# A change to a kernel

A Trainium2 kernel in Tile. Each change is traced through the code before it is run; then its result is given, and at the end why.

## The inputs

From the reference program:

~~~python
D_MODEL = 1024
BATCH = 1
SEQ = 1024
DEPTH = 1
MEM_LEN = 256
M_HEADS = 4
M_DQK = 128
M_DV = 256
CHUNK = 128
CONV_K = 4
D_HEADS = 8
D_HD = 64
D_DV = 2 * D_HD
Q_BLOCK = 128
C_HEADS = 4
C_DQK = 128
C_DV = 256
D_FF = 4 * D_MODEL
N_BRANCH = 3
EPS = 1e-6
M_QK_W = M_HEADS * M_DQK
M_V_W = M_HEADS * M_DV
D_Q_W = D_HEADS * 2 * D_HD
D_V_W = D_HEADS * D_DV
C_Q_W = C_HEADS * C_DQK
C_V_W = C_HEADS * C_DV
IN_SPLIT_SIZES = (M_QK_W, M_QK_W, M_V_W, M_HEADS, M_HEADS, M_V_W, D_Q_W, D_Q_W, D_V_W, C_Q_W)
IN_COLS = sum(IN_SPLIT_SIZES)
kernel_name = 'hybrid_mlstm_diffattn_memxattn_block'
_drawn_inputs = setup_inputs
def setup_inputs(seed: int = 0) -> dict:
    key = jax.random.key(seed)
    ks = iter(jax.random.split(key, 40))
    def nrm(shape, scale):
        return scale * jax.random.normal(next(ks), shape, jnp.float32)
    def gain(shape):
        return 1.0 + nrm(shape, 0.02)
    L = DEPTH
    return {
        'x': nrm((BATCH, SEQ, D_MODEL), 1.0),
        'mem': nrm((BATCH, MEM_LEN, D_MODEL), 1.0),
        'norm_mix_g': gain((L, D_MODEL)),
        'w_in': nrm((L, D_MODEL, IN_COLS), D_MODEL ** -0.5),
        'b_igate': nrm((L, M_HEADS), 0.1),
        'b_fgate': jnp.linspace(3.0, 6.0, M_HEADS, dtype=jnp.float32)[None, :] + nrm((L, M_HEADS), 0.1),
        'conv_w': nrm((L, CONV_K, 2 * M_QK_W), CONV_K ** -0.5),
        'conv_b': nrm((L, 2 * M_QK_W), 0.02),
        'm_norm_g': gain((L, M_V_W)),
        'dq_norm_g': gain((L, D_HD)),
        'dk_norm_g': gain((L, D_HD)),
        'lam_q1': nrm((L, D_HD), 0.1),
        'lam_k1': nrm((L, D_HD), 0.1),
        'lam_q2': nrm((L, D_HD), 0.1),
        'lam_k2': nrm((L, D_HD), 0.1),
        'subln_g': gain((L, D_DV)),
        'cq_norm_g': gain((L, C_DQK)),
        'ck_norm_g': gain((L, C_DQK)),
        'mem_norm_g': gain((L, D_MODEL)),
        'w_mem_kv': nrm((L, D_MODEL, C_Q_W + C_V_W), D_MODEL ** -0.5),
        'w_gate': nrm((L, D_MODEL, N_BRANCH * D_MODEL), D_MODEL ** -0.5),
        'b_gate': nrm((L, N_BRANCH * D_MODEL), 0.02),
        'w_proj_m': nrm((L, M_V_W, D_MODEL), M_V_W ** -0.5),
        'w_proj_d': nrm((L, D_V_W, D_MODEL), D_V_W ** -0.5),
        'w_proj_c': nrm((L, C_V_W, D_MODEL), C_V_W ** -0.5),
        'w_out': nrm((L, D_MODEL, D_MODEL), D_MODEL ** -0.5),
        'norm_mlp_g': gain((L, D_MODEL)),
        'w_up': nrm((L, D_MODEL, D_FF), D_MODEL ** -0.5),
        'w_down': nrm((L, D_FF, D_MODEL), D_FF ** -0.5),
    }
def setup_inputs(seed=0):
    import zlib
    import numpy as np
    out = dict(_drawn_inputs(seed))
    spreads = {}
    factors = {'norm_mix_g': 2.979,
     'b_igate': 64.0,
     'conv_b': 61.391,
     'm_norm_g': 46.861,
     'dq_norm_g': 6.212,
     'dk_norm_g': 6.11,
     'lam_k2': 3.673,
     'subln_g': 34.201,
     'cq_norm_g': 8.0,
     'ck_norm_g': 8.0,
     'mem_norm_g': 8.0,
     'b_gate': 8.0,
     'norm_mlp_g': 8.98}
    for name, (base, spread) in spreads.items():
        noise = np.random.default_rng([zlib.crc32(name.encode()), seed]).standard_normal(out[name].shape)
        drawn = base * np.exp(spread * noise) if base else spread * noise
        out[name] = __import__('jax').numpy.asarray(drawn.astype(out[name].dtype))
    for name, factor in factors.items():
        out[name] = (out[name] * factor).astype(out[name].dtype)
    return out
~~~

## The kernel

This version passes the check below. Parts that the changes do not touch are left out, as marked.

~~~python
import math
from contextlib import ExitStack
import numpy as np
import concourse.bass as bass
import concourse.tile as tile
from concourse import mybir
from concourse.masks import make_identity
F32 = mybir.dt.float32
F32R = mybir.dt.float32r
AF = mybir.ActivationFunctionType
ALU = mybir.AluOpType
AX = mybir.AxisListType
PSUM = bass.MemoryType.PSUM
P = 128
D = 1024
S = 1024
NT = 8
NK = 8
# ... lines 19 to 21 left out
R_MIX, R_MEM, R_MLP, R_MN, R_CB, R_CW, R_BG = 0, 8, 16, 24, 32, 40, 72
# ... lines 23 to 28 left out
    def tile(self, shape, dt, tag, name):
        return self.pools[int(tag[-1])].tile(shape, dt, tag=tag, name=name)
# ... lines 31 to 33 left out
    def tile(self, *a, **k):
        self.i += 1
        return self.pools[self.i % len(self.pools)].tile(*a, **k)
# ... lines 37 to 44 left out
class Layer:
# ... lines 46 to 49 left out
    def name(self, s):
        self.n += 1
        return f"{s}_{self.n}"
    pinned = False
    nmm, kmm = 0, 2
    def pin(self, ins):
        if self.pinned:
# ... lines 57 to 59 left out
    def transpose(self, out, x):
        self.pin(self.nc.tensor.transpose(out, x, self.ident))
# ... lines 62 to 65 left out
    def split2(self, hi, lo, src):
        self.A.copy(hi, src)
        self.V.tensor_sub(lo, src, f32(hi))
    def split(self, hi, lo, src, scale=None):
        nc = self.nc
        if scale is None:
            nc.scalar.copy(hi, src)
            nc.vector.tensor_sub(lo, src, f32(hi))
        else:
            nc.scalar.activation(hi, src, AF.Copy, scale=scale)
            nc.vector.scalar_tensor_tensor(out=lo, in0=src, scalar=scale, in1=f32(hi), op0=ALU.mult, op1=ALU.subtract)
    def mm3(self, out, l, r, first, last):
        mm = self.mm
        mm(out, l[0], r[0], start=first, stop=False)
        mm(out, l[0], r[1], start=False, stop=False)
        mm(out, l[1], r[0], start=False, stop=last)
    def rsqrt_mean(self, r, ss, width, n):
        g = self.nc.gpsimd
        g.tensor_scalar(r, ss, 1.0 / width, EPS, op0=ALU.mult, op1=ALU.add)
        g.tensor_tensor(out=r, in0=r, in1=self.mhalf[:, 0:n], op=ALU.pow)
    def load_w(self, src, n, kper):
        nc = self.nc
        nk = src.shape[1]
        out = []
        for k0 in range(0, nk, kper):
            raw = self.rp.tile([P, kper * n], F32, tag="raw", name=self.name("raw"))
            nc.sync.dma_start(raw.rearrange("p (k n) -> p k n", k=kper), src[:, k0 : k0 + kper, :])
            t = self.wp.tile([P, 2, kper * n], F32R, tag="w", name=self.name("w"))
            self.split(t[:, 0], t[:, 1], raw)
            for i in range(kper):
                out.append((t[:, 0, i * n : (i + 1) * n], t[:, 1, i * n : (i + 1) * n]))
        return out
    def mm_tile(self, n=512):
        self.nmm = (self.nmm + 1) % self.kmm
        return self.pmm.tile([P, 512], F32, tag=f"mm{self.nmm}", name=self.name("mm"))[:, 0:n]
    def tp_tile(self):
        return self.ptp.tile([P, 512], F32, tag="tp", name=self.name("tp"))
    def sc_tile(self):
        return self.psc.tile([P, 1024], F32, tag="sc", name=self.name("sc"))
    def tok_major(self, w, t, n):
        ps = self.mm_tile(n)
        for k in range(NK):
            self.mm3(
                ps,
                (self.hT[:, k, 0, t * P : (t + 1) * P], self.hT[:, k, 1, t * P : (t + 1) * P]),
                w[k],
                k == 0,
                k == NK - 1,
            )
        return ps
    def feat_major(self, w, m, hf, x):
        ps = self.mm_tile()
        s = slice(hf * 512, (hf + 1) * 512)
        for k in range(len(w)):
            self.mm3(
                ps,
                (w[k][0][:, m * P : (m + 1) * P], w[k][1][:, m * P : (m + 1) * P]),
                (x(k, 0)[:, s], x(k, 1)[:, s]),
                k == 0,
                k == len(w) - 1,
            )
        return ps
    def consts(self, tmp):
        nc, cp, a = self.nc, self.cp, self.a
        self.ident = cp.tile([P, P], F32, name="ident")
        make_identity(nc, self.ident)
        self.mhalf = cp.tile([P, 32], F32, name="mhalf")
        nc.gpsimd.memset(self.mhalf, -0.5)
        raw = tmp.tile([P, P], F32, name="vraw")
        nc.vector.memset(raw, 0.0)
        nc.sync.dma_start(raw[0:R_END, :], a["vecs"])
        ps = self.tp_tile()
        nc.tensor.transpose(ps[:, 0:P], raw, self.ident)
        self.vec = cp.tile([P, P], F32, name="vec")
        nc.vector.tensor_copy(self.vec, ps[:, 0:P])
        v = self.vec
        self.dv = cp.tile([P, 48], F32, name="dv")
        d = self.dv
        nc.vector.tensor_scalar_mul(d[:, 0:24], v[:, R_BG : R_BG + 24], 0.5)
        self.bg = d[:, 0:24]
        nc.vector.tensor_scalar_mul(d[:, 24:32], v[:, R_MN : R_MN + 8], 0.5)
        self.gmn = d[:, 24:32]
        nc.vector.tensor_scalar_mul(d[:, 32:33], v[:, R_SUB : R_SUB + 1], 1.0 - LAM_INIT)
        self.gsub = d[:, 32:33]
        nc.vector.scalar_tensor_tensor(
            out=d[:, 33:34], in0=v[:, R_CQ : R_CQ + 1], scalar=128.0**-0.5, in1=v[:, R_CK : R_CK + 1],
            op0=ALU.mult, op1=ALU.mult,
        )
        self.gc = d[:, 33:34]
        nc.vector.scalar_tensor_tensor(
            out=d[:, 34:35], in0=v[:, R_DQ : R_DQ + 1], scalar=64.0**-0.5, in1=v[:, R_DK : R_DK + 1],
            op0=ALU.mult, op1=ALU.mult,
        )
        self.gd = d[:, 34:35]
        lv = tmp.tile([P, 256], F32, name="lamv")
        nc.sync.dma_start(lv, a["lamv"].partition_broadcast(P))
        pr = tmp.tile([P, 128], F32, name="lamp")
        l4 = lv.rearrange("p (a b) -> p a b", a=4)
        nc.vector.tensor_mul(pr[:, 0:64], l4[:, 0], l4[:, 1])
        nc.vector.tensor_mul(pr[:, 64:128], l4[:, 2], l4[:, 3])
        nc.vector.tensor_reduce(d[:, 35:37], pr.rearrange("p (a b) -> p a b", a=2), axis=AX.X, op=ALU.add)
        nc.scalar.activation(d[:, 35:37], d[:, 35:37], AF.Exp)
# ... lines 168 to 258 stand in the diff
        nc, a = self.nc, self.a
        V = nc.vector
        self.pinned = True
        w = self.load_w(a["wcq"], 512, 2)
        Q, pr, pT = {}, {}, {}
        def stream():
            for t in range(NT):
                ps = self.mm_tile()
                for k in range(NK):
                    s = slice(t * P, (t + 1) * P)
                    self.mm3(ps, (self.hT[:, k, 0, s], self.hT[:, k, 1, s]), w[k], k == 0, k == NK - 1)
                    if k < NK - 1:
                        yield
                qr = pool.tile([P, 512], F32, tag="qr", name=self.name("cqr"))
                nc.scalar.copy(qr, ps)
                scr = pool.tile([P, 512], F32, tag="cscr", name=self.name("cscr"))
                nc.scalar.activation(scr, ps, AF.Square)
                r4 = pool.tile([P, 4], F32, tag="cr4", name=self.name("cr4"))
                V.tensor_reduce(r4, scr.rearrange("p (h d) -> p h d", h=4), axis=AX.X, op=ALU.add)
                self.rsqrt_mean(r4, r4, 128, 4)
                Q[t] = [qr, r4]
                yield
            for _ in range(32):
                next(self.gates)
                yield
        def turn(t):
            pt = self.tp_tile()
            for h in range(4):
                self.transpose(pt[:, h * P : (h + 1) * P], Q[t][0][:, h * P : (h + 1) * P])
            qT = pool.tile([P, 2, 512], F32R, tag="cqT", name=self.name("cqT"))
            self.split(qT[:, 0], qT[:, 1], pt, self.gc)
            Q[t].append(qT)
        def scores(t):
            _, r4, qT = Q[t]
            sc = self.sc_tile()
            for h in range(4):
                self.mm3(
                    sc[:, h * 256 : (h + 1) * 256], (qT[:, 0, h * P : (h + 1) * P], qT[:, 1, h * P : (h + 1) * P]),
                    (self.mkT[:, h, 0], self.mkT[:, h, 1]), True, True,
                )
            mx = pool.tile([P, 12], F32, tag="cmx", name=self.name("cmx"))
            V.tensor_reduce(mx[:, 0:4], sc.rearrange("p (h m) -> p h m", h=4), axis=AX.X, op=ALU.max)
            V.scalar_tensor_tensor(out=mx[:, 4:8], in0=mx[:, 0:4], scalar=-1.0, in1=r4, op0=ALU.mult, op1=ALU.mult)
            pe = pool.tile([P, D], F32, tag="cpe", name=self.name("cpe"))
            for h in range(4):
                s = slice(h * 256, (h + 1) * 256)
                nc.scalar.activation(
                    pe[:, s], sc[:, s], AF.Exp, bias=mx[:, 4 + h : 5 + h], scale=r4[:, h : h + 1],
                    accum_out=mx[:, 8 + h : 9 + h],
                )
            V.reciprocal(mx[:, 8:12], mx[:, 8:12])
            for h in range(4):
                s = slice(h * 256, (h + 1) * 256)
                V.tensor_scalar_mul(pe[:, s], pe[:, s], mx[:, 8 + h : 9 + h])
            pr[t] = pe
        def ptr(hf, h, j):
            pt = self.tp_tile()
            for i in range(4):
                c = h * 256 + j * P
                self.transpose(pt[:, i * P : (i + 1) * P], pr[hf * 4 + i][:, c : c + P])
            t = pool.tile([P, 2, 512], F32R, tag="cpT", name=self.name("cpT"))
            self.split(t[:, 0], t[:, 1], pt)
            pT[hf, h, j] = t
        def values(hf, h, v):
            c = h * 256 + v * P
            ps = self.sc_tile()[:, 0:512]
            for j in range(2):
                self.mm3(
                    ps, (self.mv[:, j, 0, c : c + P], self.mv[:, j, 1, c : c + P]),
                    (pT[hf, h, j][:, 0], pT[hf, h, j][:, 1]), j == 0, j == 1,
                )
            y = pool.tile([P, 512], F32, tag="y", name=self.name("yc"))
            if v == 0:
                nc.scalar.copy(y, ps)
            else:
                V.tensor_copy(y, ps)
            self.store_y(2, h * 2 + v, hf, y)
        items = []
        add = lambda p, f, *x: items.append((p, lambda: f(*x)))
        for t in range(NT):
            add(8 * t + 12, turn, t)
            add(8 * t + 15, scores, t)
        for hf in range(2):
            for h in range(4):
# ... lines 343 to 345 left out
                add(b + 5, values, hf, h, 0)
                add(b + 5, values, hf, h, 1)
        self.weave(stream(), items)
        self.pinned = False
    def gate_load(self):
        n = self.gate_n
        if n == 12 * NK:
            return
        g, k = divmod(n, NK)
        if k % 2 == 0:
            self.graw = self.grp.tile([P, 512], F32, tag="raw", name=self.name("raw"))
            self.nc.sync.dma_start(self.graw.rearrange("p (k n) -> p k n", k=2), self.a["wgate"][g][:, k : k + 2, :])
        t = self.gwp.tile([P, 2, 256], F32R, tag="w", name=self.name("w"))
        self.split(t[:, 0], t[:, 1], self.graw[:, k % 2 * 256 : k % 2 * 256 + 256])
        self.gw.append((t[:, 0], t[:, 1]))
        self.gate_n = n + 1
    def gate_steps(self, runs):
# ... lines 363 to 365 left out
        for run in runs:
            for r in range(run):
                while self.gate_n < (g + 1) * NK:
                    self.gate_load()
                w = self.gw[g * NK : g * NK + NK]
                for q in range(4):
                    m, hf = divmod(q, 2)
                    ft = g * 2 + m
                    s = slice(hf * 512, (hf + 1) * 512)
                    c = slice(m * P, (m + 1) * P)
                    ps = self.mm_tile()
                    for k in range(NK):
                        self.mm3(ps, (w[k][0][:, c], w[k][1][:, c]), (self.hT[:, k, 0, s], self.hT[:, k, 1, s]), k == 0, k == NK - 1)
                        if q >= 2 and k % 2 and r < run - 1:
                            self.gate_load()
                        self.gdone = (g * 4 + q) * NK + k + 1
                        if k < NK - 1:
                            yield
                    t = self.gpool.tile([P, 512], F32, tag="gt", name=self.name("gt"))
                    nc.scalar.activation(t, ps, AF.Tanh, bias=self.bg[:, ft : ft + 1], scale=0.5)
                    nc.sync.dma_start(self.gdr[ft, :, s], t)
                    yield
                g += 1
    def weave(self, stream, items):
        items = sorted(items, key=lambda i: i[0])
        pos = 0
        for _ in stream:
# ... lines 393 to 395 left out
        for _, f in items:
            f()
    def m_gates(self, pool, gi, gf):
# ... lines 399 to 403 left out
        ps = self.tp_tile()
# ... lines 405 to 410 left out
        nc.scalar.activation(e, e, AF.Exp, scale=-1.0)
# ... lines 412 to 445 left out
        nc.scalar.activation(wi, g, AF.Exp, bias=mp[:, 0:1], scale=-1.0)
        V.tensor_add(b, b, g)
        nc.scalar.activation(b, b, AF.Exp, scale=-1.0)
# ... lines 449 to 461 left out
    def m_gates2(self, pool):
        W = 32
        ps2 = self.tp_tile()
        for j, t in enumerate(self.bwa):
            self.pin(self.nc.tensor.transpose(ps2[:, j * W : (j + 1) * W], t, self.ident[0:W, 0:W]))
        self.gcol = pool.tile([P, 3 * W], F32, name="g_col")
        self.nc.vector.tensor_copy(self.gcol, ps2[:, 0 : 3 * W])
    def branch_m(self, pool, gp, tail):
# ... lines 470 to 472 left out
        self.pinned = True
# ... lines 474 to 481 left out
        wqk, wv, wo = ({} for _ in range(3))
        src = [(wv, 3, a["wmv3"], 264), (wqk, 3, a["wmqk"][3], 256), (wo, 3, a["wmo"][3], 256)]
        self.more = []
        def pieces():
            while src:
                d, hd, s, n = src.pop(0)
                d[hd] = []
                for k in range(0, NK, 2):
                    raw = self.rp.tile([P, 528], F32, tag="raw", name=self.name("raw"))
                    nc.sync.dma_start(raw[:, 0 : 2 * n].rearrange("p (k n) -> p k n", k=2), s[:, k : k + 2, :])
                    for i in range(2):
                        t = self.wp.tile([P, 2, 264], F32R, tag="w", name=self.name("w"))
                        self.split(t[:, 0, 0:n], t[:, 1, 0:n], raw[:, i * n : (i + 1) * n])
                        d[hd].append((t[:, 0, 0:n], t[:, 1, 0:n]))
                        yield
# ... lines 497 to 500 left out
        def v_tile(hd, t):
            w, n = wv[hd], 264 if hd == 3 else 256
            ps = self.mm_tile(n)
            for k in range(NK):
                s = slice(t * P, (t + 1) * P)
                self.mm3(ps, (self.hT[:, k, 0, s], self.hT[:, k, 1, s]), w[k], k == 0, k == NK - 1)
                if k < NK - 1:
                    yield
            v = va[t]
            self.split(v[:, 0, 0:256], v[:, 1, 0:256], ps[:, 0:256])
# ... lines 511 to 513 left out
            yield
        def f_tile(w, m, hf, use):
            ps = self.mm_tile()
            s, c = slice(hf * 512, (hf + 1) * 512), slice(m * P, (m + 1) * P)
            for k in range(NK):
                self.mm3(ps, (w[k][0][:, c], w[k][1][:, c]), (self.hT[:, k, 0, s], self.hT[:, k, 1, s]), k == 0, k == NK - 1)
                if k < NK - 1:
                    yield
            use(ps)
            yield
        def conv(hd, hf, j, ps):
# ... lines 525 to 530 left out
            nc.scalar.copy(x[:, 3:515], ps)
# ... lines 532 to 534 left out
            cw = lambda q: self.vec[:, R_CW + q * 8 + ft : R_CW + q * 8 + ft + 1]
            V.tensor_scalar(
                c, x[:, 3:515], cw(3), self.vec[:, R_CB + ft : R_CB + ft + 1], op0=ALU.mult, op1=ALU.add
# ... lines 538 to 541 left out
            nc.scalar.activation(th, c, AF.Tanh, scale=0.5)
# ... lines 543 to 547 left out
            if j == 0:
                self.split(t[:, 0], t[:, 1], c, qs)
            else:
                self.split(t[:, 0], t[:, 1], c)
        def inter(hd, hf):
# ... lines 553 to 560 left out
            self.split(qp[:, 0], qp[:, 1], wib, 0.25 * 128.0**-0.5)
            h["qp"] = qp
        def krows(hd, hf):
            h = H[hd, hf]
            k_ = h["cv"][1]
            pt = self.tp_tile()
            for i in range(4):
                self.transpose(pt[:, i * P : (i + 1) * P], k_[:, i * P : (i + 1) * P])
            ks = pool.tile([P, 2, 512], F32R, tag="ks", name=self.name("ks"))
            for i in range(4):
                s = slice(i * P, (i + 1) * P)
                r = W + hf * 16 + hd + i * 4
                self.split(ks[:, 0, s], ks[:, 1, s], pt[:, s], self.gcol[:, r : r + 1])
            h["ks"] = ks
        def decays(hd, hf):
# ... lines 576 to 585 left out
            for i in range(4):
                s = slice(i * P, (i + 1) * P)
# ... lines 588 to 590 left out
        def scores(hd, hf):
            h = H[hd, hf]
            qh, kh, ngb = h[0], h[1], h["ngb"]
            st = self.tp_tile()
            for i in range(4):
                s = slice(i * P, (i + 1) * P)
                self.mm3(st[:, s], (kh[:, 0, s], kh[:, 1, s]), (qh[:, 0, s], qh[:, 1, s]), True, True)
            V.tensor_mul(ngb, ngb, st)
            pT = pool.tile([P, 2, 512], F32R, tag="mpT", name=self.name("mpT"))
            self.split(pT[:, 0], pT[:, 1], ngb)
            h["pT"] = pT
        def chunk(hd, hf, i):
# ... lines 603 to 609 left out
            s = slice(i * P, (i + 1) * P)
            v = va[t]
            sc = self.sc_tile()
            num, up = sc[:, 0:258], sc[:, 512:770]
            C, Ch = H.get("C"), H.get("Ch")
            if t < NT - 1:
                self.mm3(up, (ks[:, 0, s], ks[:, 1, s]), (v[:, 0], v[:, 1]), True, True)
            self.mm3(num, (pT[:, 0, s], pT[:, 1, s]), (v[:, 0], v[:, 1]), True, t == 0)
            if t > 0:
                self.mm3(num, (qp[:, 0, s], qp[:, 1, s]), (Ch[:, 0], Ch[:, 1]), False, True)
            if t < NT - 1:
# ... lines 621 to 628 left out
                self.split(Ch[:, 0], Ch[:, 1], Cn)
# ... lines 630 to 634 left out
            nc.scalar.activation(hS[:, i], num[:, 0:256], AF.Copy, scale=den)
            scr = pool.tile([P, 256], F32, tag="mscr", name=self.name("mscr"))
            nc.scalar.activation(scr, hS[:, i], AF.Square, accum_out=ss[:, i : i + 1])
            if i == 3:
                self.rsqrt_mean(ss[:, 4:8], ss[:, 0:4], 256, 4)
        def final(hd, hf, m):
# ... lines 641 to 648 left out
            pt = self.tp_tile()
            for i in range(4):
                self.transpose(pt[:, i * P : (i + 1) * P], hS[:, i, m * P : (m + 1) * P])
            V.scalar_tensor_tensor(out=tho, in0=tho, scalar=1.0, in1=pt, op0=ALU.add, op1=ALU.mult)
            y = pool.tile([P, 512], F32, tag="y", name=self.name("ym"))
            f = hd * 2 + m
            nc.scalar.activation(y, tho, AF.Copy, scale=self.gmn[:, f : f + 1])
            self.store_y(0, f, hf, y)
        def ogate(hd, hf, ps):
            t_ = pool.tile([P, 512], F32, tag="tho", name=self.name("tho"))
            nc.scalar.activation(t_, ps, AF.Tanh, scale=0.5)
            H[hd, hf]["tho"].append(t_)
        filler = self.gates
        def stream():
            for t in range(NT):
                yield from v_tile(3, t)
            for n in range(8):
                hd, hf = heads[n // 2], n % 2
                H[hd, hf] = {"pre": [], "cv": [], "tho": []}
                for j in range(2):
                    yield from f_tile(wqk[hd], j, hf, lambda ps: conv(hd, hf, j, ps))
                if hd != 3:
                    for i in range(4):
                        yield from v_tile(hd, hf * 4 + i)
                for m in range(2):
                    yield from f_tile(wo[hd], m, hf, lambda ps: ogate(hd, hf, ps))
                if n == 0:
                    for _ in range(32):
                        next(filler)
                        yield
            for _ in range(tail * 32):
                next(filler)
                yield
        one = lambda: next(piece, None)
        def more(hd):
            src.extend([(wqk, hd, a["wmqk"][hd], 256), (wv, hd, a["wmv"][hd], 256), (wo, hd, a["wmo"][hd], 256)])
        items = []
        add = lambda p, f, *x: items.append((p, lambda: f(*x)))
# ... lines 687 to 694 left out
        add(96, src.append, (wqk, -1, None, 0)) if False else None
        for i, hd in enumerate((2, 1, 0)):
# ... lines 697 to 727 left out
        self.pinned = False
    def d_gemm(self, pool, kv, done):
# ... lines 730 to 732 left out
        def prep(raws, rr, vh):
# ... lines 734 to 736 left out
            def q_(c):
                lo = slice(64 - c * 64, 128 - c * 64)
                pt = self.other_tile()
                for i in range(4):
                    self.transpose(pt[:, i * P : (i + 1) * P], raws[i][:, c].rearrange("p a d -> p (a d)"))
                nc.scalar.activation(qT[:, c], pt, AF.Copy, scale=self.gd)
                V.scalar_tensor_tensor(
                    out=qT[lo, c], in0=pt[lo], scalar=self.gd[lo], in1=f32(qT[lo, c]), op0=ALU.mult, op1=ALU.subtract
# ... lines 745 to 749 left out
            def k_(c):
                pt = self.other_tile()
                for i in range(4):
                    self.transpose(pt[:, i * P : (i + 1) * P], raws[i][:, 2 + c].rearrange("p a d -> p (a d)"))
                nc.scalar.copy(kd[:, c], pt)
                V.tensor_sub(kl[:, c], pt, f32(kd[:, c]))
                if c == 0:
                    kv.append((qT, kd, kl, vh, rr))
            return [(4, lambda: q_(0)), (5, s_), (11, lambda: k_(0)), (19, lambda: q_(1)), (27, lambda: k_(1))]
        raw = {}
        def wload(hd, k):
            r = self.rp.tile([P, 768], F32, tag="raw", name=self.name("raw"))
# ... lines 762 to 764 left out
        def wsplit(hd, k, w):
            t = self.wp.tile([P, 2, 384], F32R, tag="w", name=self.name("w"))
            self.split(t[:, 0], t[:, 1], raw.pop((hd, k)))
# ... lines 768 to 771 left out
        for j in range(16):
            hd, hf = divmod(j, 2)
            if j == 0:
# ... lines 775 to 777 left out
                for k in range(NK):
# ... lines 779 to 783 left out
            for i in range(4):
                t = hf * 4 + i
                ps = self.mm_tile(384)
                for k in range(NK):
                    s = slice(t * P, (t + 1) * P)
                    self.mm3(ps, (self.hT[:, k, 0, s], self.hT[:, k, 1, s]), w[k], k == 0, k == NK - 1)
# ... lines 790 to 798 left out
                    while late and late[0][0] <= i * NK + k:
                        late.pop(0)[1]()
                    if k < NK - 1:
                        yield True
                rw = pool.tile([P, 4, 2, 64], F32, tag="draw", name=self.name("draw"))
                nc.scalar.copy(
                    rw, ps[:, 0:256].rearrange("p (a d) -> p a d", a=4).unsqueeze(2).broadcast_to([P, 4, 2, 64])
                )
                scr = pool.tile([P, 256], F32, tag="dscr", name=self.name("dscr"))
                nc.scalar.activation(scr, ps[:, 0:256], AF.Square)
                v = pool.tile([P, 2, P], F32R, tag="dv", name=self.name("dv"))
                self.split(v[:, 0], v[:, 1], ps[:, 256:384])
                vh.append(v)
                V.tensor_reduce(rr[:, i], scr.rearrange("p (a d) -> p a d", a=4), axis=AX.X, op=ALU.add)
                raws.append(rw)
                yield True
            rl = rr.rearrange("p a b -> p (a b)")
            self.rsqrt_mean(rl, rl, 64, 16)
            late = prep(raws, rr, vh)
            assert j < 4 or done[0] >= (j // 2 - 1) * 8
        for n in range(NK * 4):
            next(self.gates)
            while late and late[0][0] <= n:
                late.pop(0)[1]()
            yield True
    def branch_d(self, pool):
        nc = self.nc
        V = nc.vector
        self.pinned = True
        kv, done, oS, info = [], [0], {}, {}
        gemm = self.d_gemm(pool, kv, done)
        gates = self.gates
        NS = 64
        def fill(n):
            for _ in range(n):
                r = next(gemm, None)
                if r is None:
                    next(gates, None)
        def scores(s, c):
            hd, i8 = divmod(s, 8)
            hf, i = divmod(i8, 4)
            qT, rr = kv[hd * 2 + hf][0], kv[hd * 2 + hf][4]
            n = (i8 + 1) * P
            if c == 0:
                info[s] = [
                    [pool.tile([P, D], F32, tag=f"dpe{q}", name=self.name("dpe")) for q in range(2)],
# ... lines 845 to 847 left out
            sc = self.sc_tile()
            q_ = qT[:, c, i * P : (i + 1) * P]
            for h2 in range(hf + 1):
                w_ = 512 if h2 < hf else (i + 1) * P
                o = sc[:, h2 * 512 : h2 * 512 + w_]
                self.mm(o, q_, kv[hd * 2 + h2][1][:, c, 0:w_], start=True, stop=False)
                self.mm(o, q_, kv[hd * 2 + h2][2][:, c, 0:w_], start=False, stop=True)
            V.tensor_tensor_reduce(
                out=sc[:, 0:n], in0=sc[:, 0:n], in1=self.tmask[:, D - n : D], scale=1.0, scalar=-3.0e38,
                op0=ALU.add, op1=ALU.max, accum_out=t8[:, c : c + 1],
# ... lines 858 to 862 left out
            nc.scalar.activation(
                pe[c][:, 0:n], sc[:, 0:n], AF.Exp, bias=t8[:, 2 + c : 3 + c], scale=rr[:, i, c : c + 1],
                accum_out=t8[:, 4 + c : 5 + c],
# ... lines 866 to 876 left out
        def turn(s, h2):
# ... lines 878 to 881 left out
            pt = self.tp_tile()
            for j in range(nb):
                c0 = (h2 * 4 + j) * P
                self.transpose(pt[:, j * P : (j + 1) * P], info[s][0][0][:, c0 : c0 + P])
            aT = pool.tile([P, 2, 512], F32R, tag="daT", name=self.name("daT"))
            self.split(aT[:, 0, 0 : nb * P], aT[:, 1, 0 : nb * P], pt[:, 0 : nb * P])
            info[s].append(aT)
        def values(s):
            hd, i8 = divmod(s, 8)
            hf, i = divmod(i8, 4)
            t8 = info[s][1]
            po = self.po_tile()
            first = True
            for h2 in range(hf + 1):
                nb = 4 if h2 < hf else i + 1
                aT = info[s][2 + h2]
                v = kv[hd * 2 + h2][3]
                for j in range(nb):
                    s_ = slice(j * P, (j + 1) * P)
                    last = h2 == hf and j == nb - 1
                    self.mm(po[:, 0:256], aT[:, 0, s_], v[j].rearrange("p a d -> p (a d)"), start=first, stop=False)
                    self.mm(po[:, 0:128], aT[:, 1, s_], v[j][:, 0], start=False, stop=last)
                    first = False
            if i == 0:
                oS[s // 4] = pool.tile([P, 4, P], F32, tag="doS", name=self.name("doS"))
            o = oS[s // 4]
            nc.scalar.activation(o[:, i], po[:, 0:128], AF.Copy, scale=t8[:, 6:7])
            V.scalar_tensor_tensor(
                out=o[:, i], in0=po[:, 128:256], scalar=t8[:, 6:7], in1=o[:, i], op0=ALU.mult, op1=ALU.add
            )
            done[0] = s + 1
        def norm(hh, part):
            o = oS[hh]
            if part == 0:
                scr = pool.tile([P, 512], F32, tag="dscr2", name=self.name("dscr2"))
                nc.scalar.activation(scr, o.rearrange("p a d -> p (a d)"), AF.Square)
                so = pool.tile([P, 4], F32, tag="dso", name=self.name("dso"))
                V.tensor_reduce(so, scr.rearrange("p (a d) -> p a d", a=4), axis=AX.X, op=ALU.add)
                self.rsqrt_mean(so, so, 128, 4)
                info["so"] = so
            if part == 1:
                V.tensor_mul(o, o, info["so"].unsqueeze(2).broadcast_to([P, 4, P]))
            if part == 2:
                pt = self.tp_tile()
                for i in range(4):
                    self.transpose(pt[:, i * P : (i + 1) * P], o[:, i])
                y = pool.tile([P, 512], F32, tag="y", name=self.name("yd"))
                nc.scalar.activation(y, pt, AF.Copy, scale=self.gsub)
                self.store_y(1, hh // 2, hh % 2, y)
        fill(60)
        for s in range(NS + 4):
# ... lines 933 to 936 left out
            if 2 <= s < NS + 2:
                values(s - 2)
                if i == 3:
                    norm(hh, 0)
            if s < NS:
                fill(2)
            if s >= 6 and i == 2:
                norm(hh - 1, 2)
# ... lines 945 to 947 left out
            if s >= 6 and i == 1:
                norm(hh - 1, 1)
# ... lines 950 to 958 left out
        norm(15, 2)
        assert self.gdone <= 288
        while self.gdone < 288:
            next(gates)
        self.pinned = False
# ... lines 964 to 972 left out
    def wino_x(self, kp, load):
        b = load(kp)
        t = self.wino_t(b, self.nc.vector)
        xo = self.xop[kp].tile([P, 7, 2, 512], F32R, tag="xo", name=self.name("xo"))
        self.split(xo[:, 0:3, 0], xo[:, 0:3, 1], b[:, 1:4])
        self.split(xo[:, 3:7, 0], xo[:, 3:7, 1], t)
# ... lines 979 to 985 left out
    def wino_steps(self, srcs, wrp, wop, lead):
# ... lines 987 to 994 left out
        def wsp(n, split=self.split2, more=True):
            m = len(W)
            if m < len(srcs) and m <= n + lead:
                wo = wop.tile([P, 7, 2, P], F32R, tag="wo", name=self.name("wo"))
                split(wo[:, :, 0], wo[:, :, 1], raws[m][:, 1:8])
# ... lines 1000 to 1003 left out
    def wino(self, ws, load, use, first, parts):
        V, A = self.V, self.A
        self.pinned = True
        runs = [(0, (0, 1)), (1, (0, 1, 2, 3)), (0, (2, 3))] + [(u, (0, 1, 2, 3)) for u in range(2, len(ws))]
        raw, wsp, W = self.wino_steps([ws[u][:, kp] for u, kps in runs for kp in kps], self.wrp, self.wop, 3)
        X = {}
        raw()
        wsp(0, self.split)
        X[0] = self.wino_x(0, load)
        wsp(0, self.split)
        X[1] = self.wino_x(1, load)
        X[2] = self.wino_x(2, load)
        raw()
        wsp(0, self.split)
        tl = lambda n: self.ev.tile([P, 512], F32, tag=n, name=self.name(n))
        def combine(ms, psum):
            m1, m2, m6, m7, m4, m5, m3 = ms
            u2, c11, u3, c21 = m1, m2, m7, m4
            if psum:
                u2, c11, u3, c21 = (tl(n) for n in ("u2", "c11", "u3", "c21"))
                A.copy(u2, m1)
# ... lines 1025 to 1034 left out
        for r, (u, kps) in enumerate(runs):
            bank = lambda j: f"p{(7 * r + j + 4) % 8}"
            ps = [self.pw.tile([P, 512], F32, tag=bank(j), name=self.name(f"p{j}")) for j in range(7)]
            for kp in kps:
                n += 1
                if n == 2:
                    X[3] = self.wino_x(3, load)
                w, x = W[n], X[kp]
                for j, (l, q) in enumerate(self.PROD):
                    self.mm3(ps[j], (w[:, l, 0], w[:, l, 1]), (x[:, q, 0], x[:, q, 1]), kp == kps[0], kp == kps[-1])
                    if (r, kp, j) in ((0, 1, 1), (1, 1, 6), (1, 2, 6), (1, 3, 3)):
                        first(bank(7))
                if kp != kps[-1]:
                    wsp(n)
                    for f in todo.pop(n, []):
                        next(f)
            if r == 0:
                part = parts()
                for t, m in zip(part, ps):
                    A.copy(t, m)
                wsp(n)
            elif r == 2:
# ... lines 1057 to 1059 left out
                def whole():
                    c = combine(part, False)
                    yield
                    yield from use(0, c)
                next(late)
                g = whole()
                todo.update({n + 1: [late], n + 3: [g], n + 5: [g], n + 8: [g]})
            else:
# ... lines 1068 to 1072 left out
                else:
                    for f in todo.pop(n, []):
                        next(f)
                    next(g)
                    todo.setdefault(n + 1, []).append(g)
        for g in sum(todo.values(), []):
            next(g)
        self.nwino = len(runs)
        self.pinned = False
    def k_tiles(self, pool, rawp, src):
        out = []
        for k in range(NK):
            raw = rawp.tile([P, D], F32, tag="kraw", name=self.name("kraw"))
            self.nc.sync.dma_start(raw, src[k])
            t = pool.tile([P, 2, D], F32R, tag="kt", name=self.name("kt"))
            self.split(t[:, 0], t[:, 1], raw)
            out.append(t)
        return out
    def group(self, w, x, use, outer):
        q4 = [(m, hf) for m in range(2) for hf in range(2)]
        def step(ps, m, hf, k):
            c = slice(m * P, (m + 1) * P)
            self.mm3(ps, (w[k][0][:, c], w[k][1][:, c]), (x(k, 0, hf), x(k, 1, hf)), k == 0, k == NK - 1)
        if outer:
            ps = [self.mm_tile() for _ in q4]
            for k in range(NK):
# ... lines 1099 to 1102 left out
        else:
            for m, hf in q4:
                p = self.mm_tile()
                for k in range(NK):
                    step(p, m, hf, k)
                use(m, hf, p)
    def tail(self):
        tc, nc, a = self.tc, self.nc, self.a
        V, G = nc.vector, nc.gpsimd
        half = lambda d, f, hf: d[f, :, hf * 512 : (hf + 1) * 512]
        cut = lambda t, i, hf: t[:, i, hf * 512 : (hf + 1) * 512]
        def fetch(d, f, hf):
            t = self.gl.tile([P, 512], F32, tag="gl", name=self.name("gl"))
            nc.sync.dma_start(t, half(d, f, hf))
            return t
        c9 = ExitStack()
        with ExitStack() as c0:
# ... lines 1120 to 1123 left out
            rb = one.tile([P, D], F32, name="rb2")
            sp = E(name="ssq", bufs=1)
            ssq = sp.tile([P, D], F32, tag="ssq", name="ssq")
            self.gl = E(name="gl", bufs=2)
            with ExitStack() as c1:
                E = lambda *x, **k: c1.enter_context(tc.tile_pool(*x, **k))
                self.pmm, self.kmm, self.nmm = Banks(E, "pmm2"), 8, 3
                if True:
# ... lines 1132 to 1140 left out
                    hi = [[mtp.tile([P, 512], F32R, name=f"mh{k}_{hf}") for hf in range(2)] for k in range(NK)]
                    mg, lo = {}, {}
                    for bi, b in enumerate((2, 0, 1)):
                        ys = self.k_tiles(ysp, rawp, self.yd[b])
                        for g in range(4):
                            def merge(m, hf, ps):
# ... lines 1147 to 1154 left out
                                if bi == 2:
                                    V.tensor_add(t, mg[ft, hf], t)
                                    lo[ft, hf] = mlp.tile([P, 512], F32R, tag="ml", name=self.name("ml"))
                                    self.split(hi[ft][hf], lo[ft, hf], t)
# ... lines 1159 to 1170 left out
                                q = op.tile([P, 512], F32, tag="sq", name=self.name("sq"))
# ... lines 1172 to 1179 left out
            with ExitStack() as c1:
# ... lines 1181 to 1190 left out
                def load(kp):
                    b = self.xrp.tile([P, 4, 512], F32, tag="xr", name=self.name("xr"))
                    nc.sync.dma_start(
                        b.rearrange("p (k h) n -> p k (h n)", k=2),
                        self.h2d[2 * kp : 2 * kp + 2].rearrange("k p n -> p k n"),
                    )
                    return b
# ... lines 1198 to 1238 left out
    def down(self):
        tc, nc, a = self.tc, self.nc, self.a
        V = nc.vector
        half = lambda d, f, hf: d[f, :, hf * 512 : (hf + 1) * 512]
        with ExitStack() as c1:
            one_ = lambda n: c1.enter_context(tc.tile_pool(name=n, bufs=1))
            def accum(pool, n, pad):
                accs.extend(pool.tile([P, 512], F32, name=f"acc{len(accs) + i}") for i in range(n))
# ... lines 1247 to 1275 left out
            X, use1, use9 = {}, {}, {}
# ... lines 1277 to 1393 left out
    def run(self):
        tc, nc = self.tc, self.nc
        with ExitStack() as ctx:
            E = lambda *x, **k: ctx.enter_context(tc.tile_pool(*x, **k))
            self.cp = E(name="consts", bufs=1)
            with tc.tile_pool(name="ctmp", bufs=1) as ctmp, tc.tile_pool(name="ptc", bufs=1, space=PSUM) as self.ptp:
# ... lines 1400 to 1418 left out
            with ExitStack() as c1:
# ... lines 1420 to 1424 left out
                self.hT = hp.tile([P, NK, 2, S], F32R, name="hT")
                with ExitStack() as c2:
                    E2 = lambda *x, **k: c2.enter_context(tc.tile_pool(*x, **k))
                    kv = E2(name="kv", bufs=1)
                    self.wp = E2(name="wp", bufs=4)
                    self.rp = E2(name="rp", bufs=3)
                    with tc.tile_pool(name="ptmp", bufs=1) as tmp0, tc.tile_pool(name="ptmp2", bufs=2) as tmp, tc.tile_pool(name="ptmp8", bufs=8) as tmp8:
                        class T:
                            def tile(_, shape, dt, tag, name):
                                p = tmp8 if tag == "xk" else tmp if tag in ("mx", "sq", "r1", "r4") else tmp0
                                return p.tile(shape, dt, tag=tag, name=name)
                        self.phase_x(kv, T())
                    self.gates = self.gate_steps((1, 1, 1, 3, 6))
                    with tc.tile_pool(name="pc", bufs=2) as pc, tc.tile_pool(name="pc1", bufs=1) as pc1, tc.tile_pool(name="pc3", bufs=3) as pc3, tc.tile_pool(name="pc4", bufs=6) as pc4, tc.tile_pool(name="wpc", bufs=8) as self.gwp, tc.tile_pool(name="rpc", bufs=2) as self.grp:
                        class T2:
                            def tile(_, shape, dt, tag, name):
                                p = {"cpe": pc4, "cpT": pc3, "cscr": pc1, "gt": pc1, "cqT": pc1}.get(tag, pc)
                                return p.tile(shape, dt, tag=tag, name=name)
                        self.gpool = T2()
                        self.branch_c(T2())
                with tc.tile_pool(name="wpm", bufs=25) as self.wp, tc.tile_pool(name="rpm", bufs=3) as self.rp, tc.tile_pool(name="gm", bufs=1) as gm, tc.tile_pool(name="pm1", bufs=1) as pm1, tc.tile_pool(name="pm", bufs=2) as pm, tc.tile_pool(name="pm3", bufs=3) as pm3:
                    class T3:
                        def tile(_, shape, dt, tag, name):
                            p = pm3 if tag == "pre" else pm if tag in ("tho", "cv", "Ch", "C", "hss", "den") else pm1
                            return p.tile(shape, dt, tag=tag, name=name)
                    self.gpool, self.gwp, self.grp = T3(), self.wp, self.rp
                    self.branch_m(T3(), gm, 1)
                with tc.tile_pool(name="wpg", bufs=13) as self.wp, tc.tile_pool(name="rpg", bufs=3) as self.rp:
                    self.gwp, self.grp = self.wp, self.rp
                    with tc.tile_pool(name="pg", bufs=2) as self.gpool:
                        for _ in range(3 * 32):
                            next(self.gates)
                    with tc.tile_pool(name="pd", bufs=2) as pd, tc.tile_pool(name="pd3", bufs=3) as pd3, tc.tile_pool(name="pdm", bufs=1) as pdm, tc.tile_pool(name="pd5", bufs=7) as pd5, tc.tile_pool(name="pdv", bufs=5) as pdv, tc.tile_pool(name="pdv2", bufs=17) as pdv2, tc.tile_pool(name="pd4", bufs=4) as pd4:
# ... lines 1458 to 1464 left out
                            def tile(_, shape, dt, tag, name):
                                tag = "dscr2" if tag == "gt" else tag
                                p = pd5 if tag == "draw" else pdv if tag == "drr" else pdv2 if tag == "dv" else pd4 if tag in ("dk", "dkl") else pdm if tag == "dpe1" else pd3 if tag in ("daT", "dst") else pdm if tag in ("dscr", "dscr2", "y") else pd
                                return p.tile(shape, dt, tag=tag, name=name)
                        self.gpool = T4()
                        self.branch_d(T4())
                    with tc.tile_pool(name="pgh", bufs=2) as self.gpool:
# ... lines 1472 to 1475 left out
def pack(i):
# ... lines 1477 to 1484 left out
    kv = i["w_mem_kv"][0]
# ... lines 1486 to 1529 left out
~~~

## The check

Each version is built for the chip and then run in the instruction-level simulator with its race detector on. The run must end, and the outputs must be finite and agree with the reference within bounds. A version can fail by a data race, a semaphore race, a deadlock, NaN or inf, wrong values, a read of memory that it has not written, or a refusal by the build. The simulator fills memory that was never written with NaN and refuses most reads of bytes that still belong to an earlier tile. Tile gives a tile its slot at its first write; tiles of one tag take their slots in the order in which the code first writes them, while other ready work may be reordered; a deadlock over slots is found when the kernel is built. The race detector takes semaphore waits and drains, with what follows from them, as order. Queue order serves between TensorE's matmuls and transposes, except in the row-tile case below; on another engine it does not order a compute instruction's write after an earlier compute instruction's read, whatever the distance. It also counts as data races, when nothing orders them, two engines on one PSUM bank and 32-partition quadrant, reads included; two matmuls from different row tiles of one tiling mode into one bank and quadrant; and two Pool instructions in which different Q7 cores both read or both write the same 16 partitions, the cores being counted from each operand's start partition. A wait on an engine's compute instruction covers its earlier compute instructions. Most reads of SBUF or PSUM bytes last written under another tensor's name are refused, padding included.

## Change 1, to the kernel above

~~~diff
--- before.py
+++ after.py
@@ -168,91 +168,104 @@
         nc.vector.tensor_scalar_add(d[:, 37:38], d[:, 36:37], -LAM_INIT)
         nc.vector.tensor_sub(d[:, 37:38], d[:, 37:38], d[:, 35:36])
         self.nlam = d[:, 37:38]
-    def norm_rows(self, src, r1, scr):
-        nc = self.nc
-        nc.scalar.activation(scr, src, AF.Square, accum_out=r1)
+    def row_scale(self, src, r1, scr):
+        self.nc.scalar.activation(scr, src, AF.Square, accum_out=r1)
         self.rsqrt_mean(r1, r1, D, 1)
-        nc.vector.tensor_scalar_mul(src, src, r1)
-    def mem_kv(self, pool, tmp, xs):
-        nc, a = self.nc, self.a
-        memT = tmp.tile([P, NK, 2, 256], F32R, tag="memT", name="memT")
-        for k in range(0, NK, 2):
-            ps = self.tp_tile()
-            for i in range(2):
-                for t in range(2):
-                    nc.tensor.transpose(
-                        ps[:, (i * 2 + t) * P : (i * 2 + t + 1) * P], xs[t][:, (k + i) * P : (k + i + 1) * P], self.ident
-                    )
-            for i in range(2):
-                self.split(
-                    memT[:, k + i, 0], memT[:, k + i, 1], ps[:, i * 256 : (i + 1) * 256],
-                    self.vec[:, R_MEM + k + i : R_MEM + k + i + 1],
-                )
-        self.mkT = pool.tile([P, 4, 2, 256], F32R, name="mkT")
-        self.mv = pool.tile([P, 2, 2, D], F32R, name="mv")
-        def proj(w, t):
-            ps = self.mm_tile()
-            for k in range(NK):
-                self.mm3(
-                    ps, (memT[:, k, 0, t * P : (t + 1) * P], memT[:, k, 1, t * P : (t + 1) * P]), w[k], k == 0, k == NK - 1
-                )
-            return ps
-        w = self.load_w(a["wkv"][0], 512, 2)
-        for t in range(2):
-            ps = proj(w, t)
-            kr = tmp.tile([P, 512], F32, tag="kr", name=self.name("kr"))
-            nc.scalar.copy(kr, ps)
-            scr = tmp.tile([P, D], F32, tag="sq", name=self.name("scr"))
-            nc.scalar.activation(scr[:, 0:512], ps, AF.Square)
-            r4 = tmp.tile([P, 4], F32, tag="r4", name=self.name("r4"))
-            nc.vector.tensor_reduce(r4, scr[:, 0:512].rearrange("p (h d) -> p h d", h=4), axis=AX.X, op=ALU.add)
-            self.rsqrt_mean(r4, r4, 128, 4)
-            for h in range(4):
-                nc.vector.tensor_scalar_mul(kr[:, h * P : (h + 1) * P], kr[:, h * P : (h + 1) * P], r4[:, h : h + 1])
-            pt = self.tp_tile()
-            for h in range(4):
-                nc.tensor.transpose(pt[:, h * P : (h + 1) * P], kr[:, h * P : (h + 1) * P], self.ident)
-            p4 = pt.rearrange("p (h t) -> p h t", h=4)
-            self.split(self.mkT[:, :, 0, t * P : (t + 1) * P], self.mkT[:, :, 1, t * P : (t + 1) * P], p4)
-        for g in range(2):
-            w = self.load_w(a["wkv"][1 + g], 512, 2)
-            yield
-            for t in range(2):
-                ps = proj(w, t)
-                s = slice(g * 512, (g + 1) * 512)
-                self.split(self.mv[:, t, 0, s], self.mv[:, t, 1, s], ps)
     def phase_x(self, kv, tmp):
         nc, a = self.nc, self.a
         def load(src, tag):
             x = tmp.tile([P, D], F32, tag=tag, name=self.name(tag))
             nc.sync.dma_start(x, src)
             return x
+        def scale(x, tag="r1"):
+            r = tmp.tile([P, 1], F32, tag=tag, name=self.name("r1"))
+            scr = tmp.tile([P, D], F32, tag="sq", name=self.name("scr"))
+            self.row_scale(x, r, scr)
+            return r
+        self.pinned = True
+        mem = [load(a["mem"][t * P : (t + 1) * P, :], "mx") for t in range(2)]
+        rm = [scale(x, f"rm{t}") for t, x in enumerate(mem)]
+        memT = tmp.tile([P, NK, 2, 256], F32R, tag="memT", name="memT")
+        self.mkT = kv.tile([P, 4, 2, 256], F32R, name="mkT")
+        self.mv = kv.tile([P, 2, 2, D], F32R, name="mv")
+        def mem_turn(k):
+            ps = self.tp_tile()
+            for t in range(2):
+                for i in range(2):
+                    j = i * 2 + t
+                    self.transpose(ps[:, j * P : (j + 1) * P], mem[t][:, (k + i) * P : (k + i + 1) * P])
+            for i in range(2):
+                self.split(
+                    memT[:, k + i, 0], memT[:, k + i, 1], ps[:, i * 256 : (i + 1) * 256],
+                    self.vec[:, R_MEM + k + i : R_MEM + k + i + 1],
+                )
+        def proj(w, ps, k):
+            for t in range(2):
+                c = slice(t * P, (t + 1) * P)
+                self.mm3(ps[t], (memT[:, k, 0, c], memT[:, k, 1, c]), w[k], k == 0, k == NK - 1)
+        def keys(t, ps):
+            kr = tmp.tile([P, 512], F32, tag=f"kr{t}", name=self.name("kr"))
+            nc.scalar.activation(kr, ps, AF.Copy, scale=rm[t])
+            scr = tmp.tile([P, D], F32, tag="sq", name=self.name("scr"))
+            nc.scalar.activation(scr[:, 0:512], ps, AF.Square, scale=rm[t])
+            r4 = tmp.tile([P, 4], F32, tag="r4", name=self.name("r4"))
+            nc.vector.tensor_reduce(r4, scr[:, 0:512].rearrange("p (h d) -> p h d", h=4), axis=AX.X, op=ALU.add)
+            self.rsqrt_mean(r4, r4, 128, 4)
+            for h in range(4):
+                nc.vector.tensor_scalar_mul(kr[:, h * P : (h + 1) * P], kr[:, h * P : (h + 1) * P], r4[:, h : h + 1])
+            return kr
+        def key_turn(t, kr):
+            pt = self.tp_tile()
+            for h in range(4):
+                self.transpose(pt[:, h * P : (h + 1) * P], kr[:, h * P : (h + 1) * P])
+            p4 = pt.rearrange("p (h t) -> p h t", h=4)
+            self.split(self.mkT[:, :, 0, t * P : (t + 1) * P], self.mkT[:, :, 1, t * P : (t + 1) * P], p4)
+        def values(g, ps):
+            s = slice(g * 512, (g + 1) * 512)
+            for t in range(2):
+                self.split(self.mv[:, t, 0, s], self.mv[:, t, 1, s], ps[t], rm[t])
+        xs, sc = [], {}
+        def x_turn(hf, k):
+            if k % 2 == 0:
+                sc[hf] = self.sc_tile()
+            ps = sc[hf][:, k % 2 * 512 : k % 2 * 512 + 512]
+            for i in range(4):
+                self.transpose(ps[:, i * P : (i + 1) * P], xs[4 * hf + i][:, k * P : (k + 1) * P])
+            s = slice(hf * 512, (hf + 1) * 512)
+            self.split(self.hT[:, k, 0, s], self.hT[:, k, 1, s], ps, self.vec[:, R_MIX + k : R_MIX + k + 1])
         def norm(x):
-            r = tmp.tile([P, 1], F32, tag="r1", name=self.name("r1"))
-            scr = tmp.tile([P, D], F32, tag="sq", name=self.name("scr"))
-            self.norm_rows(x, r, scr)
-        mem = [load(a["mem"][t * P : (t + 1) * P, :], "mx") for t in range(2)]
-        for x in mem:
-            norm(x)
-        gen = self.mem_kv(kv, tmp, mem)
-        next(gen)
-        xs = [load(a["x"][t * P : (t + 1) * P, :], "xk") for t in range(NT)]
-        def half(hf):
-            for x in xs[4 * hf : 4 * hf + 4]:
-                norm(x)
-            for k in range(NK):
-                if k % 2 == 0:
-                    sc = self.sc_tile()
-                ps = sc[:, k % 2 * 512 : k % 2 * 512 + 512]
-                for i in range(4):
-                    self.transpose(ps[:, i * P : (i + 1) * P], xs[4 * hf + i][:, k * P : (k + 1) * P])
-                s = slice(hf * 512, (hf + 1) * 512)
-                self.split(self.hT[:, k, 0, s], self.hT[:, k, 1, s], ps, self.vec[:, R_MIX + k : R_MIX + k + 1])
-        half(0)
-        next(gen)
-        half(1)
-        for _ in gen:
-            pass
+            nc.vector.tensor_scalar_mul(x, x, scale(x))
+        w = self.load_w(a["wkv"][0], 512, 2)
+        mem_turn(0)
+        mem_turn(2)
+        xs.extend(load(a["x"][t * P : (t + 1) * P, :], "xk") for t in range(NT))
+        ps = [self.mm_tile() for _ in range(2)]
+        for k in range(NK):
+            proj(w, ps, k)
+            if k in (1, 3):
+                mem_turn(k + 3)
+        kr = [keys(t, ps[t]) for t in range(2)]
+        w = self.load_w(a["wkv"][1], 512, 2)
+        sv = self.sc_tile()
+        pv = [sv[:, 0:512], sv[:, 512:]]
+        for k in range(NK):
+            proj(w, pv, k)
+            if k < 4:
+                norm(xs[k])
+        values(0, pv)
+        for t in range(2):
+            key_turn(t, kr[t])
+        w = self.load_w(a["wkv"][2], 512, 2)
+        ps = [self.mm_tile() for _ in range(2)]
+        for k in range(NK):
+            x_turn(0, k)
+            proj(w, ps, k)
+            if k % 2:
+                norm(xs[4 + k // 2])
+        values(1, ps)
+        for k in range(NK):
+            x_turn(1, k)
+        self.pinned = False
     def store_y(self, b, kt, hf, y):
         self.nc.sync.dma_start(self.yd[b][kt, :, hf * 512 : (hf + 1) * 512], y)
     def branch_c(self, pool):
~~~

### Trace

1. The diff by place.
 - `norm_rows` becomes `row_scale`: Square with accumulator, then `rsqrt_mean`, no in-place multiply.
 - `mem_kv` (a generator) goes; its parts become closures in `phase_x`.
 - `scale(x, tag)`: a [P,1] tile (tag `r1`, `rm0` or `rm1`) and a `sq` tile.
 - `pinned` is True through `phase_x`.
 - `mem_turn`: `tp` tile, writes `memT`. `proj`: one k for both t, into two PSUM outputs.
 - `keys`, `key_turn`, `values`: tags `kr0`/`kr1`, `sq`, `r4`, `tp`, with `rm[t]` as scale.
 - `x_turn`: `sc` tiles into `hT`. `norm`: scales x in place.
 - Main sequence: three `load_w`, interleaved with these. Value group 0 now lands in an `sc` tile.

2. Is the postponed row scale algebraically right? Earlier, mem rows were multiplied by r before the transpose. Now `memT` holds gain × raw mem, and `proj` uses `memT[:, k, 0, c]` as stationary operand, so output partition p is token t*128+p. `rm[t]` is [P,1] over the same tokens. `kr = Copy(ps * rm)` and `Square(scale=rm[t])` give the earlier kr and its square. `values` does `split(..., ps[t], rm[t])`: hi = Copy(rm·ps), lo = ps·rm − hi. Every linear product carries the factor exactly once, and the softmax side sees the same keys.

3. Are the operands legal? ScalarE takes a [128,1] pointer scale, as the Trainium skill's ScalarE page states. `scalar_tensor_tensor` reads one PSUM tensor (`ps[t]`), one SBUF tensor (hi) and a pointer scalar; the PSUM page permits one PSUM tensor input and does not count pointer scalars. `rsqrt_mean` on Pool sees only SBUF tiles (`r`, `r4`, `mhalf`). All operands here start at partition 0. No objection arises.

4. Does each `memT` column block exist before `proj` reads it? `mem_turn(0)` writes k 0,1; `mem_turn(2)` writes 2,3. Loop: k=0 projects; k=1 projects, then `mem_turn(4)` writes 4,5; k=3 projects, then `mem_turn(6)` writes 6,7; k=4 reads block 4, k=7 reads 7. Inside `mem_turn`, `j = i * 2 + t` puts (i,t) at columns (2i+t)·128, and the split takes `i*256:(i+1)*256`, token-ordered for block k+i. The loop order t-then-i changes only issue order. Complete.

5. Do `w` slots hold? `load_w(..., 512, 2)` makes 4 tiles; `wp` has 4. Load 0 fills all four. Load 1's first writes stand after the first k loop, in which the last reader of tile 3 is `proj` k=7. Load 2 stands after the second loop likewise. `raw` has 3 slots, the fourth waiting only for a split. Each slot's last reader precedes its next writer in code, so code order itself is a feasible schedule.

6. PSUM tiles alive together. First `ps`: nmm goes 1, then 0, so tags `mm1` and `mm0`; both are read by `keys(0)` and `keys(1)` before the next pair, made after load 2, again `mm1` and `mm0`. Two tags, one live tile each, so one slot per tag suffices. `sv` is one [P,1024] tile: `sv[:, 0:512]` and `sv[:, 512:]` are 2048 bytes each, one bank apiece. Does interleaving t=0 and t=1 groups let one start flag wipe the other? The PSUM page limits the zero region to one 2 KiB bank per quadrant; the groups are in different banks, so each accumulates 24 products undisturbed. The `ps` pair are separate tiles, hence separate banks.

7. `sc` slots: `sv` is last read in `values(0, pv)`, before `x_turn(0,0)`. `x_turn` makes a tile at k=0,2,4,6 and its halves are read at k and k+1. At k=1, `sc[0]` is the k=0 tile, columns 512:1024. The last, k=7 with hf=1, uses the k=6 tile of `sc[1]`. One slot would be enough whatever the unseen count. `tp`: each tile is filled and read inside one call.

8. Could the pinning close a cycle? The body of `pin` is left out (lines 57 to 59), as is `mm`; `branch_c` uses the same switch. If TensorE is held to code order, a deadlock needs some instruction, on whatever engine, awaiting something that is not earlier in code. Steps 4 to 7 found producers and slot releases all earlier. At the third loop, `x_turn(0,0)` awaits normed `xs[0..3]`, done in the second loop at k=0..3; `proj` awaits load 2, written before it. The last `x_turn(1,k)` awaits xs[4..7], normed at k=1,3,5,7 with index 4+k//2 = 4,5,6,7. `pinned` returns to False at the end, and `branch_c` raises it again. No backward edge.

9. SBUF tags. `T.tile` sends `xk` to 8 slots, `mx`, `sq`, `r1`, `r4` to 2, others to 1. `rm0` and `rm1` are separate one-slot tags, each allocated once, so both survive until `values(1)`. With a shared `r1` tag the x norms would have recycled them; the distinct tags prevent that. `kr0` and `kr1` live from `keys` to `key_turn` in their own slots. Both `mem` tiles stay raw until `mem_turn(6)`; nothing overwrites them in place. `xk` has exactly 8 tiles.

10. Space. hT 64 KiB, kv 8+16, wp 4×8=32, rp 3×4=12, xk 32, mx 8, sq 8, memT 16, kr0 and kr1 4: 200 KiB, plus six small columns. In the same outer scope `branch_c` holds hT, kv, wp, rp (132) plus qr and y 8, cscr, gt, cqT 8, cpT 12, cpe 24, wpc 16, rpc 4: 204 KiB plus four small tiles. Six columns against `cr4` and `cmx` pairs are tens of bytes either way, while the gap is 4096 bytes. Unseen outer tiles are common to both scopes, so the existing peak covers the new phase.

11. Coverage of outputs. `mkT`: `key_turn(0)` and `(1)` write tokens 0:128 and 128:256 for all four heads, hi and lo. `mv`: `values(0)` and `values(1)` write both t and both 512-column halves. `hT`: 8 k by 2 halves. Names resolve: `keys` has a local `kr`, `key_turn` takes it as parameter, `xs` is filled before the first `x_turn`. The arguments of `tensor_scalar_mul(x, x, scale(x))` evaluate first, so r is computed from the unscaled x and the write of x follows the Square read; Tile tracks that dependence across engines.

12. Weighing. No fault was met. The riskiest new access is the late read of `rm[t]` in `values(1, ps)`, after eight more calls of `scale`; `scale(x, f"rm{t}")` with its one-slot private tag closes it. Next is the two open groups in `sv`, closed by the bank split at column 512. Residual doubt lies in the unseen `pin` body and any unseen caller of the removed methods. The forecast is that the version passes.

Verdict before the run: it passes the check (chance of passing: 91 in 100).

### Result

The version passed the check.

## Why change 1 passed

A near version deadlocked:

~~~text
DeadlockException: Deadlock detected!
Tile raw_194_1315 (needed by I-1316, InstDMACopy from kernel.py::370) is waiting for a slot of tag 'raw' of pool 'rpc' (bufs=2); all of that tag's slots are held by raw_188_1299, raw_191_1307.
Tile r1_45_326 (needed by I-328, InstActivation from kernel.py::172) is waiting for a slot of tag 'r1' of pool 'ptmp2' (bufs=2); all of that tag's slots are held by r1_4_140, r1_6_145.
Tile w_82_635 (needed by I-636, InstTensorCopy from kernel.py::72) is waiting for a slot of tag 'w' of pool 'wp' (bufs=4); all of that tag's slots are held by w_56_412, w_58_417, w_60_422, w_62_427.
[cut]
~~~

From that version to this one:

~~~diff
--- before.py
+++ after.py
@@ -178,6 +178,6 @@
             nc.sync.dma_start(x, src)
             return x
-        def scale(x):
-            r = tmp.tile([P, 1], F32, tag="r1", name=self.name("r1"))
+        def scale(x, tag="r1"):
+            r = tmp.tile([P, 1], F32, tag=tag, name=self.name("r1"))
             scr = tmp.tile([P, D], F32, tag="sq", name=self.name("scr"))
             self.row_scale(x, r, scr)
@@ -185,5 +185,5 @@
         self.pinned = True
         mem = [load(a["mem"][t * P : (t + 1) * P, :], "mx") for t in range(2)]
-        rm = [scale(x) for x in mem]
+        rm = [scale(x, f"rm{t}") for t, x in enumerate(mem)]
         memT = tmp.tile([P, NK, 2, 256], F32R, tag="memT", name="memT")
         self.mkT = kv.tile([P, 4, 2, 256], F32R, name="mkT")
@@ -205,5 +205,5 @@
                 self.mm3(ps[t], (memT[:, k, 0, c], memT[:, k, 1, c]), w[k], k == 0, k == NK - 1)
         def keys(t, ps):
-            kr = tmp.tile([P, 512], F32, tag="kr", name=self.name("kr"))
+            kr = tmp.tile([P, 512], F32, tag=f"kr{t}", name=self.name("kr"))
             nc.scalar.activation(kr, ps, AF.Copy, scale=rm[t])
             scr = tmp.tile([P, D], F32, tag="sq", name=self.name("scr"))
~~~

The easiest place to break was the lifetime of the two memory row scales. `rm[t]` is now read by `keys` and, last, by `values(1, ps)`. Between its write and that read, eight `norm` calls each take an `r1` tile, and `r1` has two slots. In this version `scale(x, f"rm{t}")` gives each scale its own one-slot tag, so `r1` serves only the short-lived x norms.

The near version kept both scales under `r1`. Its message says so: `r1_45_326` waits while "all of that tag's slots are held by r1_4_140, r1_6_145", the first two `r1` tiles. By the printed code, `norm(xs[0])` cannot start until `values(1, ps)` has read at least one of them and so freed its slot. Before that, in code order, `x_turn(0, k)` transposes the normed `xs[0..3]`. With `self.pinned = True`, TensorE is likely held to that order, so the third projection sits behind those transposes and the cycle closes. The `pin` body is left out.

The `w` and `rpc` `raw` waits are likely consequences. The deciding rule, that a slot stays held until its tile's last reader, comes from the message and Tile's slot allocation. In the old code `norm_rows` consumed each scale at once.

On a chip. No chip run of this version is shown, and a pass in the simulator leaves that open.

The trace in hindsight. Step 9 decided it by giving `rm0` and `rm1` private slots until `values(1)`; step 12 rightly names that as the riskiest access, and its eight calls recount correctly. One sentence of step 9 is false: "the x norms would have recycled them". Live tiles are not recycled; the third `r1` tile waits, and the build deadlocks. The space sums recount to 200 and 204 KiB. Step 8 rested on the left-out `pin` body; the pass settles its doubt about a cycle. Whether the single `kr` tag of the near version would also block alone is not run, and the cut message shows no `kr` tile.

To carry over. When a change postpones the use of a small per-row scale, count the tiles of the same tag that are live at once up to its last read, and check that the tag's slots cover them or that the scale has its own tag.
